# A change to a kernel

A Trainium2 kernel in Tile. Each change is traced through the code before it is run; then its result is given, and at the end why.

## The inputs

From the reference program:

~~~python
D_MODEL = 1024
BATCH = 1
SEQ = 512
DEPTH = 2
N_A = DEPTH // 2
N_B = DEPTH - N_A
HG_HEADS = 8
HG_EXPAND = 128
HG_FDIM = HG_HEADS * HG_EXPAND
HG_HEAD_V = D_MODEL // HG_HEADS
HG_CHUNK = 64
DA_HEADS = 8
DA_HEAD_DIM = D_MODEL // (2 * DA_HEADS)
DA_V_DIM = 2 * DA_HEAD_DIM
DA_QDIM = DA_HEADS * 2 * DA_HEAD_DIM
DA_VDIM_TOTAL = DA_HEADS * DA_V_DIM
Q_BLOCK = 128
REL_BUCKETS = 32
REL_MAX_DIST = 128
D_FF = 2816
CONV_W = 3
EPS = 1e-6
kernel_name = 'yoco_hgrn2_diffattn_convffn'
_drawn_inputs = setup_inputs
def setup_inputs(seed: int = 0) -> dict:
    key = jax.random.key(seed)
    ks = jax.random.split(key, 22)
    def nrm(k, shape, scale):
        return jax.random.normal(k, shape, jnp.float32) * scale
    def gain(k, shape):
        return 1.0 + nrm(k, shape, 0.02)
    D = D_MODEL
    return {
        'x': nrm(ks[0], (BATCH, SEQ, D), 1.0),
        'a_w_in': nrm(ks[1], (N_A, D, 3 * HG_FDIM + HG_HEADS * HG_HEAD_V), D ** -0.5),
        'a_w_out': nrm(ks[2], (N_A, HG_HEADS * HG_HEAD_V, D), (HG_HEADS * HG_HEAD_V) ** -0.5),
        'a_gnorm': gain(ks[3], (N_A, HG_HEADS * HG_HEAD_V)),
        'a_lb_logits': nrm(ks[4], (N_A + 1, HG_FDIM), 0.5),
        'b_w_q': nrm(ks[5], (N_B, D, DA_QDIM), D ** -0.5),
        'b_w_o': nrm(ks[6], (N_B, DA_VDIM_TOTAL, D), DA_VDIM_TOTAL ** -0.5),
        'b_lam_q1': nrm(ks[7], (N_B, DA_HEAD_DIM), 0.1),
        'b_lam_k1': nrm(ks[8], (N_B, DA_HEAD_DIM), 0.1),
        'b_lam_q2': nrm(ks[9], (N_B, DA_HEAD_DIM), 0.1),
        'b_lam_k2': nrm(ks[10], (N_B, DA_HEAD_DIM), 0.1),
        'b_subln': gain(ks[11], (N_B, DA_V_DIM)),
        'kv_norm': gain(ks[12], (D,)),
        'kv_w': nrm(ks[13], (D, DA_QDIM + DA_VDIM_TOTAL), D ** -0.5),
        'rel_table': nrm(ks[14], (REL_BUCKETS, DA_HEADS), 0.5),
        'norm_mix': gain(ks[15], (DEPTH, D)),
        'norm_ffn': gain(ks[16], (DEPTH, D)),
        'ffn_w_up': nrm(ks[17], (DEPTH, D, 2 * D_FF), D ** -0.5),
        'ffn_conv_w': nrm(ks[18], (DEPTH, CONV_W, 2 * D_FF), CONV_W ** -0.5),
        'ffn_conv_b': nrm(ks[19], (DEPTH, 2 * D_FF), 0.02),
        'ffn_w_down': nrm(ks[20], (DEPTH, D_FF, D), D_FF ** -0.5),
        'final_norm': gain(ks[21], (D,)),
    }
def setup_inputs(seed=0):
    import zlib
    import numpy as np
    out = dict(_drawn_inputs(seed))
    spreads = {}
    factors = {'a_gnorm': 4.178,
     'b_lam_k1': 24.272,
     'b_lam_q2': 21.912,
     'b_lam_k2': 33.955,
     'b_subln': 24.53,
     'kv_norm': 4.083,
     'norm_ffn': 2.907,
     'final_norm': 7.537,
     'b_lam_q1': 8.0,
     'ffn_conv_b': 2.777}
    for name, (base, spread) in spreads.items():
        noise = np.random.default_rng([zlib.crc32(name.encode()), seed]).standard_normal(out[name].shape)
        drawn = base * np.exp(spread * noise) if base else spread * noise
        out[name] = __import__('jax').numpy.asarray(drawn.astype(out[name].dtype))
    for name, factor in factors.items():
        out[name] = (out[name] * factor).astype(out[name].dtype)
    return out
~~~

## The kernel

This version passes the check below. Parts that the changes do not touch are left out, as marked.

~~~python
import math
from contextlib import ExitStack
import numpy as np
import concourse.bass as bass
import concourse.tile as tile
from concourse import mybir
from concourse._compat import with_exitstack
F32 = mybir.dt.float32
F32R = mybir.dt.float32r
I32 = mybir.dt.int32
AF = mybir.ActivationFunctionType
ALU = mybir.AluOpType
AX = mybir.AxisListType
PSUM = bass.MemoryType.PSUM
P = 128
T = 512
D = 1024
KD = D // P
NH = 8
# ... lines 20 to 25 stand in the diff
    def enter(self, ctx):
        tc = self.tc
        self.cp = ctx.enter_context(tc.tile_pool(name="const", bufs=1))
        self.wp = ctx.enter_context(tc.tile_pool(name="weights", bufs=3))
# ... lines 30 to 36 stand in the diff
            self.nc.sync.dma_start(t, src)
        return t
    def split(self, x, hi, lo, gain=None):
        nc = self.nc
        if gain is None:
            nc.scalar.copy(hi, x)
            nc.vector.tensor_tensor(lo, x, hi.bitcast(F32), ALU.subtract)
        else:
            nc.scalar.activation(hi, x, AF.Identity, scale=gain)
            nc.vector.scalar_tensor_tensor(lo, x, gain, hi.bitcast(F32), ALU.mult, ALU.subtract)
    def x_split(self, n, g, pool=None):
        pool = pool or self.xp
        g = None if g is None else self.gain(g, n)
        hi = pool.tile([P, T], F32R, tag="xs", name=f"xh{n}", bufs=2 * KD)
        lo = pool.tile([P, T], F32R, tag="xs", name=f"xl{n}", bufs=2 * KD)
        self.split(self.x[n], hi, lo, g)
        return hi, lo
# ... lines 54 to 59 stand in the diff
            self.split(st[:, :width], hi[:, :width], lo[:, :width])
        else:
            for k in range(width // cols):
                c = slice(k * cols, (k + 1) * cols)
                self.split(st[:, c], hi[:, c], lo[:, c], self.gain(gain, k0 + k))
        return hi, lo
    def mm3(self, out, s, m, start, stop):
        mm = self.nc.tensor.matmul
# ... lines 68 to 75 stand in the diff
            j = k - w[2] if len(w) > 2 else k
            c = slice(j * P, (j + 1) * P)
            self.mm3(ps, (hi[:, c], lo[:, c]), xs[k], k == first, k == last)
    def proj_first(self, items, xs, last=KD - 1):
        for ps, w in items:
# ... lines 81 to 86 stand in the diff
            nc.scalar.activation(acc, x, AF.Square)
        else:
            sq = self.sp.tile([P, T], F32, tag="sq", name="sq", bufs=2)
            nc.scalar.activation(sq, x, AF.Square)
            nc.vector.tensor_tensor(acc, acc, sq, ALU.add)
    def rsqrt(self, ms, name):
        v, sp = self.nc.vector, self.sp
        def tmp(dt=F32):
            return sp.tile([P, 4], dt, tag="rs", name=f"rs_{name}", bufs=6)
        i, j = tmp(I32), tmp(I32)
        v.tensor_scalar(i, ms.bitcast(I32), 1, None, ALU.logical_shift_right)
        v.tensor_scalar(j, i, -1.0, float(0x5F3759DF), ALU.mult, ALU.add)
        r = j.bitcast(F32)
        for _ in range(3):
            t, u, rn = tmp(), tmp(), tmp()
            v.scalar_tensor_tensor(t, r, -0.5, ms, ALU.mult, ALU.mult)
            v.tensor_tensor(u, t, r, ALU.mult)
# ... lines 104 to 112 stand in the diff
        nc.vector.tensor_scalar(ms, ss[:, 0:4], 1.0 / n, EPS, ALU.mult, ALU.add)
        rc = sp.tile([P, 4], F32, tag="rcol", name=f"rcol_{name}")
        nc.vector.tensor_copy(rc, self.rsqrt(ms, name))
# ... lines 116 to 149 stand in the diff
            om = hp.tile([P, NH], F32, tag="om", name="om")
            s.activation(lb, dl, AF.Sigmoid)
            s.activation(om, dl, AF.Sigmoid, scale=-1.0)
# ... lines 153 to 156 left out
            oacc = hp.tile([P, T], F32, tag="oacc", name="oacc")
            ys = [(hp.tile([P, T], F32R, tag=f"yh{h}", name=f"yh{h}"),
                   hp.tile([P, T], F32R, tag=f"yl{h}", name=f"yl{h}")) for h in range(NH)]
            def big(tag, name, bufs):
# ... lines 161 to 174 stand in the diff
                        c = slice((k % 4) * 256, (k % 4) * 256 + 256)
                        self.mm3(ps[:, :256], (xs[k][0][:, tk], xs[k][1][:, tk]), (hi[:, c], lo[:, c]),
                                 k == 0, k == KD - 1)
                    s.activation(vt[:, j], ps[:, :256], AF.Identity, scale=rc[:, j:j + 1])
                return vt
            def prep(h, f_ps, q_ps):
                tmp = lambda nm: big("tmp", nm, 4)
                fe = tmp("fe")
                v.tensor_tensor(fe, f_ps, rb, ALU.mult)
                sf, sn = tmp("sf"), tmp("sn")
                s.activation(sf, fe, AF.Sigmoid)
                s.activation(sn, fe, AF.Sigmoid, scale=-1.0)
# ... lines 187 to 193 stand in the diff
                s.activation(sq, qe, AF.Sigmoid)
                r1 = hp.tile([P, 10, P], F32, tag="r1", name="r1", bufs=2)
# ... lines 196 to 202 left out
                v.tensor_tensor(r1[:, 8], r1[:, 9], F4[:, 1], ALU.mult)
                suf = hp.tile([P, 2, P], F32, tag="suf", name="suf")
                tot = hp.tile([P, P], F32, tag="tot", name="tot")
# ... lines 206 to 212 stand in the diff
                v.tensor_tensor(k4v[:, 0:2], kv_[:, 0:2], suf, ALU.mult)
                ks[4] = k4
                r2 = hp.tile([P, 7, 32, 4], F32, tag="r2", name="r2", bufs=1)
# ... lines 216 to 225 left out
                v.tensor_tensor(su2[:, 1], t4[:, 2], t4[:, 3], ALU.mult)
# ... lines 227 to 238 stand in the diff
                    v.tensor_tensor(q16v[:, i_], r2[:, ty], bc4(t4[:, 0]), ALU.mult)
                b, tt = 16, tot16
                while b < 128:
                    n = T // (2 * b)
# ... lines 243 to 249 stand in the diff
                    v.tensor_tensor(half(kn)[:, 0], half(ks[b])[:, 0], bcb(tv[:, 1]), ALU.mult)
# ... lines 251 to 254 left out
                far = hp.tile([P, 3, P], F32, tag="far", name="far")
                q128 = qs[128]
                v.tensor_scalar(far[:, 0], q128[:, 256:384], tt[:, 1:2], None, ALU.mult)
                v.tensor_scalar(far[:, 1], q128[:, 384:512], tt[:, 2:3], None, ALU.mult)
                v.tensor_scalar(far[:, 2], far[:, 1], tt[:, 1:2], None, ALU.mult)
# ... lines 260 to 266 stand in the diff
                    row = slice(32 * g, 32 * g + 32)
                    mm(pa[row, c * P:c * P + 80], ks[1][:, st], r1[:, :, 8 * bk:8 * bk + 8],
# ... lines 269 to 275 stand in the diff
                       qs[16][:, 32 * bk + 16:32 * bk + 32], start=True, stop=True, tile_position=(0, 32 * g))
                for u in range(8):
                    c, g = u // 2, u % 2
                    mm(pb[64 * g:64 * g + 32, 64 + c * 32:96 + c * 32], ks[32][:, 64 * u:64 * u + 32],
                       qs[32][:, 64 * u + 32:64 * u + 64], start=True, stop=True, tile_position=(0, 64 * g))
# ... lines 281 to 287 stand in the diff
                mm(ch(pc, 1), ch(k128, 0), far[:, 0], start=True, stop=True)
                mm(ch(pc, 2), ch(k128, 0), far[:, 2], start=True, stop=True)
# ... lines 290 to 294 left out
                sdv = sdt.rearrange("p c (n i) -> p c i n", i=4)
                mk = self.mask
                p1 = pav[:, :, 0:80].rearrange("p c (y n) -> p c y n", y=10)
                m1 = mk[:, 0:80].rearrange("p (y n) -> p y n", y=10)
# ... lines 299 to 312 stand in the diff
                    row = slice(32 * g, 32 * g + 32)
                    s.copy(sct[row, :, 32 * g:32 * g + 32], sdt[row])
                for g in range(2):
                    row = slice(64 * g, 64 * g + 32)
                    s.copy(sct[row, :, 64 * g + 32:64 * g + 64],
                           pb[row, 64:192].rearrange("p (c o) -> p c o", c=4))
                s.copy(sct[0:64, :, 64:128], pb[0:64, 192:448].rearrange("p (c o) -> p c o", c=4))
# ... lines 320 to 326 stand in the diff
                    n0 = (0, 3, 5)
# ... lines 328 to 330 left out
            def gate(h, g_ps):
                ge, sg = big("tmp", "ge", 4), big("tmp", "sg", 4)
                v.tensor_tensor(ge, g_ps, rb, ALU.mult)
                s.activation(sg, ge, AF.Sigmoid)
# ... lines 335 to 376 stand in the diff
                self.proj(ps, w, ys, range(k0, k0 + wd), 0, kt - 1)
            finish(n, ps)
    def ffn(self, layer, xs, acc, on_tile):
        tc, nc, a = self.tc, self.nc, self.a
# ... lines 381 to 392 stand in the diff
                u = us[count % 3]
# ... lines 394 to 401 left out
            def pair(j, pg, pv):
                cg = conv(pg, j)
                s.activation(cg, cg, AF.Silu)
                cv = conv(pv, KF + j)
# ... lines 406 to 477 stand in the diff
                t = ap.tile([P, T], F32, tag=tag, name=tag)
                v.tensor_tensor(t, ps, by, ALU.mult)
                return t
            def values(qt):
# ... lines 482 to 488 stand in the diff
                        c = slice((k % 4) * 256, (k % 4) * 256 + 256)
                        self.mm3(ps[:, :256], (xkv[k][0][:, tk], xkv[k][1][:, tk]), (hi[:, c], lo[:, c]),
                                 k == 0, k == KD - 1)
                    s.activation(vt[:, j], ps[:, :256], AF.Identity, scale=rc[:, j:j + 1])
# ... lines 493 to 574 stand in the diff
    with ExitStack() as ctx:
# ... lines 576 to 583 stand in the diff
            def on_tile(n):
                if g is not None:
# ... lines 586 to 600 stand in the diff
        t.ffn(0, xs, acc, nxt[2])
        if stop == "x2":
            return dump()
        xs, acc, nxt = nxt[0], nxt[1], stage(4)
# ... lines 605 to 607 left out
        xs, acc, nxt = nxt[0], nxt[1], stage(None)
# ... lines 609 to 619 stand in the diff
    k, n = w.shape
    return np.ascontiguousarray(w.reshape(k // P, P, n // P, P).transpose(2, 1, 0, 3).reshape(n // P, P, k))
# ... lines 622 to 641 left out
    rel = 128 - (np.arange(384) - 127)
# ... lines 643 to 646 left out
    hot = np.zeros((32, 384), np.float32)
# ... lines 648 to 651 left out
    neg = np.broadcast_to(np.where(rel >= 0, 0, -1e30).astype(np.float32), (NH, 384))
    return hot, np.ascontiguousarray(neg)
def pack(i):
    hot, neg = t5_buckets()
# ... lines 656 to 659 left out
    d = {
        "x_t": np.ascontiguousarray(i["x"][0].T).reshape(KD, P, T),
        "w_fqg": fqg,
        "w_i": by_quarter(iv),
# ... lines 664 to 674 stand in the diff
        "w_down": np.stack([by_tile(w) for w in i["ffn_w_down"]]),
# ... lines 676 to 685 stand in the diff
def kernel(**inputs):
# ... lines 687 to 698 left out
~~~

## The check

Each version is built for the chip and then run in the instruction-level simulator with its race detector on. The run must end, and the outputs must be finite and agree with the reference within bounds. A version can fail by a data race, a semaphore race, a deadlock, NaN or inf, wrong values, a read of memory that it has not written, or a refusal by the build. The simulator fills memory that was never written with NaN and refuses most reads of bytes that still belong to an earlier tile. Tile gives a tile its slot at its first write; tiles of one tag take their slots in the order in which the code first writes them, while other ready work may be reordered; a deadlock over slots is found when the kernel is built. The race detector takes semaphore waits and drains, with what follows from them, as order. Queue order serves between TensorE's matmuls and transposes, except in the row-tile case below; on another engine it does not order a compute instruction's write after an earlier compute instruction's read, whatever the distance. It also counts as data races, when nothing orders them, two engines on one PSUM bank and 32-partition quadrant, reads included; two matmuls from different row tiles of one tiling mode into one bank and quadrant; and two Pool instructions in which different Q7 cores both read or both write the same 16 partitions, the cores being counted from each operand's start partition. A wait on an engine's compute instruction covers its earlier compute instructions. Most reads of SBUF or PSUM bytes last written under another tensor's name are refused, padding included.

## Change 1, to the kernel above

~~~diff
--- before.py
+++ after.py
@@ -20,6 +20,7 @@
 DFF = 2816
 KF = DFF // P
 EPS = 1e-6
+KB, QB = 6, 3
 class Trunk:
     def __init__(self, tc, a, o):
         self.tc, self.nc, self.a, self.o = tc, tc.nc, a, o
@@ -30,7 +31,6 @@
         self.xp = ctx.enter_context(tc.tile_pool(name="xsplit", bufs=2 * KD))
         self.sp = ctx.enter_context(tc.tile_pool(name="small", bufs=2))
         self.dp = ctx.enter_context(tc.tile_pool(name="scratch", bufs=1, space=bass.MemoryType.DRAM))
-        self.ps = ctx.enter_context(tc.tile_pool(name="psum", bufs=1, space=PSUM))
     def const(self, shape, name, src=None, dt=F32):
         t = self.cp.tile(shape, dt, tag=name, name=name)
         if src is not None:
@@ -54,6 +54,8 @@
     def weights(self, src, width=1024, gain=None, k0=0, cols=P):
         st = self.wp.tile([P, 1024], F32, tag="wst", name="wst", bufs=3)
         self.nc.sync.dma_start(st[:, :width], src)
+        return self.weight_parts(st, width, gain, k0, cols)
+    def weight_parts(self, st, width=1024, gain=None, k0=0, cols=P):
         hi = self.wp.tile([P, 1024], F32R, tag="whi", name="whi")
         lo = self.wp.tile([P, 1024], F32R, tag="wlo", name="wlo")
         if gain is None:
@@ -68,8 +70,12 @@
         mm(out, s[0], m[0], start=start, stop=False)
         mm(out, s[0], m[1], start=False, stop=False)
         mm(out, s[1], m[0], start=False, stop=stop)
-    def bank(self, tag, bufs):
-        return self.ps.tile([P, T], F32, tag=tag, name=tag, bufs=bufs)
+    def banks(self, ctx, name, **tags):
+        self.ps = ctx.enter_context(self.tc.tile_pool(name=f"ps_{name}", bufs=1, space=PSUM, reuse_waits="tile"))
+        self.tags = tags
+    def bank(self, tag="mm"):
+        n, size = self.tags[tag]
+        return self.ps.tile([P, size * T], F32, tag=tag, name=tag, bufs=n)
     def proj(self, ps, w, xs, ks, first=0, last=KD - 1):
         hi, lo = w[0], w[1]
         for k in ks:
@@ -81,6 +87,10 @@
             self.proj(ps, w, xs, range(last))
         for ps, w in items:
             self.proj(ps, w, xs, [last])
+    def proj_across(self, items, xs):
+        for k in range(KD):
+            for ps, w in items:
+                self.proj(ps, w, xs, [k])
     def sq_add(self, acc, x, first):
         nc = self.nc
         if first:
@@ -104,9 +114,9 @@
             v.scalar_tensor_tensor(rn, u, 1.5, r, ALU.add, ALU.mult)
             r = rn
         return r
-    def rstd(self, acc, name, n=D):
+    def rstd(self, acc, name, n=D, tag="mm"):
         nc, sp = self.nc, self.sp
-        ss = self.bank("mm", 4)
+        ss = self.bank(tag)
         for c in range(4):
             nc.tensor.matmul(ss[:, c:c + 1], acc[:, c * P:(c + 1) * P], self.ones[:, 0:1], start=True, stop=True)
         ms = sp.tile([P, 4], F32, tag="rms", name=f"rms_{name}")
@@ -116,34 +126,44 @@
         dg = sp.tile([P, 4, P], F32, tag="rdiag", name=f"rdiag_{name}", bufs=1)
         for c in range(4):
             nc.vector.tensor_scalar(dg[:, c], self.ident, rc[:, c:c + 1], None, ALU.mult)
-        rb_ps = self.bank("mm", 4)
+        rb_ps = self.bank(tag)
         nc.tensor.matmul(rb_ps, self.ones, dg.rearrange("p c t -> p (c t)"), start=True, stop=True)
         rb = sp.tile([P, T], F32, tag="rbc", name=f"rbc_{name}")
         nc.scalar.copy(rb, rb_ps)
-        return rb, rc
+        return rb, rc, rb_ps
     def setup(self):
         nc, a = self.nc, self.a
-        self.ident = self.const([P, P], "ident", a["c_ident"])
+        self.gains = self.cp.tile([P, 7, KD], F32, tag="gains", name="gains")
+        nc.scalar.dma_start(self.gains, a["gains"])
+        self.x = [self.const([P, T], f"x{n}") for n in range(KD)]
         self.ones = self.const([P, P], "ones")
         nc.gpsimd.memset(self.ones, 1.0)
-        self.eps = self.const([P, 1], "eps")
-        nc.gpsimd.memset(self.eps, EPS)
-        self.gains = self.const([P, 7, KD], "gains", a["gains"])
-        self.mask = self.const([P, 144], "mask", a["c_mask"], I32)
-        self.lbl = self.const([P, 2, NH], "lbl", a["lb"])
-        self.x = [self.const([P, T], f"x{n}") for n in range(KD)]
-        self.cw = self.const([P, 2, 3, 2 * KF], "cw", a["conv_w"])
-        self.cb = self.const([P, 2, 2 * KF], "cb", a["conv_b"])
-        self.subg = self.const([P, 1], "subg", a["subln"])
-        self.bias_vector()
+    def setup_rest(self):
+        nc, a = self.nc, self.a
+        pk = self.cp.tile([P, 497], F32, tag="pack", name="pack")
+        nc.scalar.dma_start(pk, a["pack"])
+        self.ident = pk[:, 0:128]
+        self.lbl = pk[:, 128:144].rearrange("p (r h) -> p r h", r=2)
+        self.cw = pk[:, 144:408].rearrange("p (l i n) -> p l i n", l=2, i=3)
+        self.cb = pk[:, 408:496].rearrange("p (l n) -> p l n", l=2)
+        self.subg = pk[:, 496:497]
+        self.mask = self.cp.tile([P, 144], I32, tag="mask", name="mask")
+        nc.scalar.dma_start(self.mask, a["c_mask"])
     def gain(self, which, n):
         return self.gains[:, which, n:n + 1]
-    def hgrn(self, xs, acc, on_tile):
+    def hgrn(self, start, xs, acc, on_tile):
         tc, nc, a, sp = self.tc, self.nc, self.a, self.sp
         v, s = nc.vector, nc.scalar
         with ExitStack() as ctx:
             hp = ctx.enter_context(tc.tile_pool(name="hgrn", bufs=1))
-            rb, rc = self.rstd(acc, "n0")
+            self.banks(ctx, "hgrn", mm=(4, 1), at=(4, 1))
+            f_w, q_w = start
+            f_ps, q_ps = self.bank(), self.bank()
+            self.proj_across([(f_ps, f_w), (q_ps, q_w)], xs)
+            self.setup_rest()
+            for n in range(KD):
+                self.sq_add(acc, self.x[n], n == 0)
+            rb, rc, _ = self.rstd(acc, "n0", tag="at")
             dl = hp.tile([P, NH], F32, tag="dl", name="dl")
             v.tensor_tensor(dl, self.lbl[:, 0], self.lbl[:, 1], ALU.subtract)
             lb = hp.tile([P, NH], F32, tag="lb", name="lb")
@@ -161,14 +181,14 @@
                 return hp.tile([P, T], F32, tag=tag, name=name, bufs=bufs)
             def project(n):
                 w = self.weights(a["w_fqg"][n])
-                ps = self.bank("mm", 4)
+                ps = self.bank("mm")
                 self.proj(ps, w, xs, range(KD))
                 return ps
             def values(qt):
                 ws = [self.weights(a["w_i"][qt, hf]) for hf in range(2)]
                 vt = hp.tile([P, 4, 256], F32, tag="vt", name="vt", bufs=2)
                 for j in range(4):
-                    ps = self.bank("mm", 4)
+                    ps = self.bank("mm")
                     tk = slice(j * P, (j + 1) * P)
                     for k in range(KD):
                         hi, lo = ws[k // 4]
@@ -187,7 +207,7 @@
                 F = big("F", "F", 1)
                 v.tensor_scalar(F, sf, om[:, h:h + 1], lb[:, h:h + 1], ALU.mult, ALU.add)
                 ks = {}
-                ks[1] = big("K", "k1", 5)
+                ks[1] = big("K", "k1", KB)
                 v.tensor_scalar(ks[1], sn, om[:, h:h + 1], None, ALU.mult)
                 qe, sq = tmp("qe"), tmp("sq_")
                 v.tensor_tensor(qe, q_ps, rb, ALU.mult)
@@ -206,7 +226,7 @@
                 v.tensor_tensor(suf[:, 1], F4[:, 2], F4[:, 3], ALU.mult)
                 v.tensor_tensor(suf[:, 0], F4[:, 1], suf[:, 1], ALU.mult)
                 v.tensor_tensor(tot, F4[:, 0], suf[:, 0], ALU.mult)
-                k4 = big("K", "k4", 5)
+                k4 = big("K", "k4", KB)
                 kv_, k4v = by4(ks[1]), by4(k4)
                 s.copy(k4v[:, 3], kv_[:, 3])
                 v.tensor_tensor(k4v[:, 2], kv_[:, 2], F4[:, 3], ALU.mult)
@@ -227,12 +247,12 @@
                 v.tensor_tensor(su2[:, 0], t4[:, 1], su2[:, 1], ALU.mult)
                 v.tensor_tensor(tot16, t4[:, 0], su2[:, 0], ALU.mult)
                 by16 = lambda t: t.rearrange("p (n i o) -> p i n o", i=4, o=4)
-                k16 = big("K", "k16", 5)
+                k16 = big("K", "k16", KB)
                 s.copy(by16(k16)[:, 3], by16(k4)[:, 3])
                 v.tensor_tensor(by16(k16)[:, 2], by16(k4)[:, 2], bc4(t4[:, 3]), ALU.mult)
                 v.tensor_tensor(by16(k16)[:, 0:2], by16(k4)[:, 0:2], bc4(su2), ALU.mult)
                 ks[16] = k16
-                qs = {16: big("Q", "q16", 3)}
+                qs = {16: big("Q", "q16", QB)}
                 q16v = by16(qs[16])
                 s.copy(q16v[:, 0], r2[:, 0])
                 for i_, ty in ((1, 1), (2, 4), (3, 6)):
@@ -243,7 +263,7 @@
                     tv = tt.rearrange("p (n h) -> p h n", h=2)
                     half = lambda t: t.rearrange("p (n h o) -> p h n o", h=2, o=b)
                     bcb = lambda t: t.unsqueeze(2).broadcast_to([P, n, b])
-                    qn, kn = big("Q", f"q{2 * b}", 3), big("K", f"k{2 * b}", 5)
+                    qn, kn = big("Q", f"q{2 * b}", QB), big("K", f"k{2 * b}", KB)
                     s.copy(half(qn)[:, 0], half(qs[b])[:, 0])
                     v.tensor_tensor(half(qn)[:, 1], half(qs[b])[:, 1], bcb(tv[:, 0]), ALU.mult)
                     s.copy(half(kn)[:, 1], half(ks[b])[:, 1])
@@ -260,7 +280,7 @@
                 return r1, r2, qs, ks, far
             def intra(h, vt, r1, r2, qs, ks, far):
                 mm = nc.tensor.matmul
-                pa = self.bank("at", 4)
+                pa = self.bank("at")
                 for bk in range(16):
                     c, g = bk // 4, bk % 4
                     st = slice(32 * bk, 32 * bk + 32)
@@ -269,7 +289,7 @@
                        start=True, stop=True, tile_position=(0, 32 * g))
                     mm(pa[row, c * P + 80:c * P + 128], ks[4][:, st], r2[:, 1:7, 2 * bk:2 * bk + 2, :],
                        start=True, stop=True, tile_position=(0, 32 * g))
-                pb = self.bank("at", 4)
+                pb = self.bank("at")
                 for bk in range(16):
                     c, g = bk // 4, bk % 4
                     mm(pb[32 * g:32 * g + 32, c * 16:c * 16 + 16], ks[16][:, 32 * bk:32 * bk + 32],
@@ -281,7 +301,7 @@
                 for c in range(4):
                     mm(pb[0:64, 192 + c * 64:256 + c * 64], ks[64][:, P * c:P * c + 64],
                        qs[64][:, P * c + 64:P * c + 128], start=True, stop=True, tile_position=(0, 0))
-                pc, pd = self.bank("at", 4), self.bank("at", 4)
+                pc, pd = self.bank("at"), self.bank("at")
                 ch = lambda t, c: t[:, c * P:(c + 1) * P]
                 q128, k128 = qs[128], ks[128]
                 mm(ch(pc, 0), ch(k128, 0), ch(q128, 1), start=True, stop=True)
@@ -299,14 +319,17 @@
                 p2 = pav[:, :, 80:128].rearrange("p c (y n o) -> p c y n o", y=6, o=4)
                 m2 = mk[:, 80:128].rearrange("p (y n o) -> p y n o", y=6, o=4)
                 sd16 = sdt.rearrange("p c (n i o) -> p c i n o", i=4, o=4)
-                for c in range(4):
-                    v.copy_predicated(sdv[:, c], m1[:, 0:4], p1[:, c, 0:4])
-                    v.copy_predicated(sdv[:, c, 1:4], m1[:, 4:9:2], p1[:, c, 4:9:2])
-                    v.copy_predicated(sdv[:, c, 2:4], m1[:, 5:8:2], p1[:, c, 5:8:2])
-                    v.copy_predicated(sdv[:, c, 3], m1[:, 9], p1[:, c, 9])
-                    v.copy_predicated(sd16[:, c, 1:4], m2[:, 0:3], p2[:, c, 0:3])
-                    v.copy_predicated(sd16[:, c, 2:4], m2[:, 3:5], p2[:, c, 3:5])
-                    v.copy_predicated(sd16[:, c, 3], m2[:, 5], p2[:, c, 5])
+                def put(dst, m, src):
+                    m = m.unsqueeze(1).broadcast_to([P, 4] + list(m.shape)[1:])
+                    v.copy_predicated(dst, m, src)
+                put(sdv[:, :, 0:4], m1[:, 0:4], p1[:, :, 0:4])
+                put(sdv[:, :, 1:4], m1[:, 4:9:2], p1[:, :, 4:9:2])
+                put(sdv[:, :, 2:4], m1[:, 5:8:2], p1[:, :, 5:8:2])
+                put(sdv[:, :, 3], m1[:, 9], p1[:, :, 9])
+                for n in range(2):
+                    put(sd16[:, :, 1:4, n], m2[:, 0:3, n], p2[:, :, 0:3, n])
+                    put(sd16[:, :, 2:4, n], m2[:, 3:5, n], p2[:, :, 3:5, n])
+                    put(sd16[:, :, 3, n], m2[:, 5, n], p2[:, :, 5, n])
                 m16 = mk[:, 128:144].unsqueeze(1).broadcast_to([P, 4, 16])
                 v.copy_predicated(sdt[:, :, 16:32], m16, pb[:, 0:64].rearrange("p (c o) -> p c o", c=4))
                 for g in range(4):
@@ -320,7 +343,7 @@
                 sco = hp.tile([P, 6, P], F32, tag="sco", name="sco")
                 v.tensor_copy(sco[:, 0:4], pc.rearrange("p (c o) -> p c o", c=4))
                 s.copy(sco[:, 4:6], pd[:, 0:256].rearrange("p (c o) -> p c o", c=2))
-                po = self.bank("at", 4)
+                po = self.bank("at")
                 vh = lambda j: vt[:, j, (h % 2) * P:(h % 2 + 1) * P]
                 for j in range(4):
                     mm(ch(po, j), vh(j), sct[:, j], start=True, stop=(j == 0))
@@ -335,42 +358,58 @@
                 gg = big("gg", "gg", 2)
                 v.tensor_tensor(gg, ge, sg, ALU.mult)
                 return gg
-            def readout(h, po, gg):
+            def keep(h, po):
+                o = big("o", "o", 2)
+                self.sq_add(oacc, po, h == 0)
+                s.copy(o, po)
+                return o
+            def readout(h, o, gg):
                 y = big("tmp", "y", 4)
-                self.sq_add(oacc, po, h == 0)
-                v.scalar_tensor_tensor(y, po, self.gain(6, h), gg, ALU.mult, ALU.mult)
+                v.scalar_tensor_tensor(y, o, self.gain(6, h), gg, ALU.mult, ALU.mult)
                 self.split(y, *ys[h])
+            vt, pr, o = {}, {}, {}
             for h in range(NH):
-                f_ps = project(3 * h)
-                q_ps = project(3 * h + 1)
-                pr = prep(h, f_ps, q_ps)
+                if h:
+                    f_ps, q_ps = project(3 * h), project(3 * h + 1)
+                pr[h] = prep(h, f_ps, q_ps)
                 if h % 2 == 0:
-                    vt = values(h // 2)
-                g_ps = project(3 * h + 2)
-                gg = gate(h, g_ps)
-                po = intra(h, vt, *pr)
-                readout(h, po, gg)
-            rb2, _ = self.rstd(oacc, "o")
+                    vt[h // 2] = values(h // 2)
+                if h:
+                    o[h - 1] = keep(h - 1, intra(h - 1, vt[(h - 1) // 2], *pr.pop(h - 1)))
+                if h > 1:
+                    readout(h - 2, o[h - 2], gate(h - 2, project(3 * h - 4)))
+                if h == 2:
+                    self.bias_vector()
+            gg = [gate(h, project(3 * h + 2)) for h in (NH - 2, NH - 1)]
+            readout(NH - 2, o[NH - 2], gg[0])
+            o[NH - 1] = keep(NH - 1, intra(NH - 1, vt[3], *pr.pop(NH - 1)))
+            readout(NH - 1, o[NH - 1], gg[1])
+            memo = []
+            def rb2():
+                if not memo:
+                    memo.append(self.rstd(oacc, "o", tag="at")[0])
+                return memo[0]
             self.residual(a["w_ao"], ys, KD, on_tile, rb2, True)
-    def residual(self, w_src, ys, kt, on_tile, rb=None, late=False):
-        nc, v = self.nc, self.nc.vector
+    def residual(self, w_src, ys, kt, on_tile, rb=None, late=False, extra=()):
+        v = self.nc.vector
         def finish(n, ps):
             if rb is not None:
                 t = self.sp.tile([P, T], F32, tag="res", name="res", bufs=1)
-                v.tensor_tensor(t, ps, rb, ALU.mult)
+                v.tensor_tensor(t, ps, rb(), ALU.mult)
                 v.tensor_tensor(self.x[n], self.x[n], t, ALU.add)
             else:
                 v.tensor_tensor(self.x[n], self.x[n], ps, ALU.add)
             on_tile(n)
         n0 = 0
         if late:
-            n0 = 3
-            items = [(self.bank("mm", 4), self.weights(w_src[n])) for n in range(n0)]
+            banks = [self.bank() for _ in range(self.tags["mm"][0] - 1)] + list(extra)
+            n0 = min(len(banks), 3)
+            items = [(banks[n], self.weights(w_src[n])) for n in range(n0)]
             self.proj_first(items, ys, kt - 1)
             for n in range(n0):
                 finish(n, items[n][0])
         for n in range(n0, KD):
-            ps = self.bank("mm", 4)
+            ps = self.bank()
             for k0 in range(0, kt, 8):
                 wd = min(8, kt - k0)
                 w = self.weights(w_src[n, :, k0 * P:(k0 + wd) * P], wd * P) + (k0,)
@@ -381,12 +420,13 @@
         v, s = nc.vector, nc.scalar
         with ExitStack() as ctx:
             fp = ctx.enter_context(tc.tile_pool(name=f"ffn{layer}", bufs=1, reuse_waits="tile"))
+            self.banks(ctx, f"ffn{layer}", mm=(8, 1))
             us = [fp.tile([P, T + 2], F32, tag=f"u{i}", name=f"u{i}") for i in range(3)]
             for u in us:
                 nc.gpsimd.memset(u[:, 0:2], 0.0)
             hid = [(fp.tile([P, T], F32R, tag=f"hh{j}", name=f"hh{j}"),
                     fp.tile([P, T], F32R, tag=f"hl{j}", name=f"hl{j}")) for j in range(KF)]
-            rb, _ = self.rstd(acc, f"f{layer}")
+            rb, _, _ = self.rstd(acc, f"f{layer}")
             count = 0
             def conv(ps, n):
                 nonlocal count
@@ -406,72 +446,69 @@
                 v.tensor_tensor(cv, cv, cg, ALU.mult)
                 self.split(cv, *hid[j])
             up = a["w_up"][layer]
-            first = [(self.bank("mm", 4), self.weights(up[n])) for n in range(3)]
+            first = [(self.bank("mm"), self.weights(up[n])) for n in range(3)]
             self.proj_first(first, xs)
-            ps3 = self.bank("mm", 4)
+            ps3 = self.bank("mm")
             self.proj(ps3, self.weights(up[3]), xs, range(KD))
             pair(0, first[0][0], first[1][0])
             pair(1, first[2][0], ps3)
             for j in range(2, KF):
                 pp = []
                 for n in (2 * j, 2 * j + 1):
-                    ps = self.bank("mm", 4)
+                    ps = self.bank("mm")
                     self.proj(ps, self.weights(up[n]), xs, range(KD))
                     pp.append(ps)
                 pair(j, *pp)
             self.residual(a["w_down"][layer], hid, KF, on_tile)
     def bias_vector(self):
-        with self.tc.tile_pool(name="bias", bufs=1) as bp:
-            self._bias_vector(bp)
-    def _bias_vector(self, bp):
         nc, a = self.nc, self.a
-        def tmp(shape, name, src=None):
-            t = bp.tile(shape, F32, tag=name, name=name)
-            if src is not None:
-                nc.sync.dma_start(t, src)
-            return t
-        tab = tmp([32, NH], "tab", a["rel_table"])
-        hot = tmp([32, 384], "hot", a["c_hot"])
-        neg = tmp([NH, 384], "neg", a["c_neg"])
-        ps = self.bank("at", 4)
-        nc.tensor.matmul(ps[:NH, :384], tab, hot, start=True, stop=True)
-        u = tmp([NH, 384], "bvec")
-        nc.vector.tensor_tensor(u, ps[:NH, :384], neg, ALU.add)
+        tab = self.sp.tile([P, T], F32, tag="sq", name="btab", bufs=2)
+        nc.scalar.dma_start(tab[0:32, 0:NH + 384], a["rel"])
+        u = self.sp.tile([P, T], F32, tag="sq", name="bvec", bufs=2)
+        nc.scalar.dma_start(u[0:NH, 0:384], a["c_neg"])
+        ps = self.bank("at")
+        nc.tensor.matmul(ps[:NH, :384], tab[0:32, 0:NH], tab[0:32, NH:NH + 384], start=True, stop=True)
+        nc.vector.tensor_tensor(u[0:NH, 0:384], u[0:NH, 0:384], ps[:NH, :384], ALU.add)
         self.bdram = self.dp.tile([NH, 384], F32, tag="bdram", name="bdram")
-        nc.sync.dma_start(self.bdram, u)
-        lm = tmp([64, 4], "lam", a["lam"])
-        pr = tmp([64, 2], "lamp")
-        nc.vector.tensor_tensor(pr, lm[:, 0:4:2], lm[:, 1:4:2], ALU.mult)
-        pl = self.bank("at", 4)
-        nc.tensor.matmul(pl[:, 0:2], self.ones[0:64, :], pr, start=True, stop=True)
-        e = tmp([P, 2], "lame")
-        nc.scalar.activation(e, pl[:, 0:2], AF.Exp)
-        self.lam = self.const([P, 2, 4], "lamc")
-        nc.gpsimd.memset(self.lam[:, 0], 1.0)
-        d = tmp([P, 1], "lamd")
-        nc.vector.tensor_tensor(d, e[:, 1:2], e[:, 0:1], ALU.subtract)
-        for i in range(4):
-            nc.vector.tensor_scalar(self.lam[:, 1, i:i + 1], d, -LAMBDA_INIT, None, ALU.add)
+        nc.sync.dma_start(self.bdram, u[0:NH, 0:384])
     def attention(self, xkv, acc, on_tile):
         tc, nc, a = self.tc, self.nc, self.a
         v, s = nc.vector, nc.scalar
         mm = nc.tensor.matmul
         with ExitStack() as ctx:
             ap = ctx.enter_context(tc.tile_pool(name="attn", bufs=2, reuse_waits="tile"))
-            rb, rc = self.rstd(acc, "n1")
-            rbq = ap.tile([P, T], F32, tag="rbq", name="rbq", bufs=1)
-            v.tensor_scalar(rbq, rb, 0.125, None, ALU.mult)
-            nb = ap.tile([P, NH, 256], F32, tag="nb", name="nb", bufs=1)
+            self.banks(ctx, "attn", mm=(2, 1), sc=(2, 2), ot=(2, 1))
             anti = ap.tile([P, P], F32, tag="anti", name="anti", bufs=1)
             nc.sync.dma_start(anti, a["c_anti"])
-            for h0 in range(0, NH, 2):
-                hk = ap.tile([P, 2, 256], F32, tag="hk", name="hk", bufs=2)
+            nb = ap.tile([P, NH, 256], F32, tag="nb", name="nb", bufs=1)
+            def bias(h0):
+                hk = ap.tile([P, 2, 256], F32, tag="pm", name="hk")
                 for i in range(2):
                     row = self.bdram[h0 + i, 0:256]
                     nc.sync.dma_start(hk[:, i], bass.AP(row.tensor, row.offset, [[1, P], [1, 256]]))
-                pb = self.bank("at", 4)
+                pb = self.bank("ot")
                 mm(pb, anti, hk.rearrange("p i x -> p (i x)"), start=True, stop=True)
                 s.copy(nb[:, h0:h0 + 2].rearrange("p i x -> p (i x)"), pb)
+            def minus_lambda():
+                lm = ap.tile([64, 4], F32, tag="lm", name="lm", bufs=1)
+                nc.sync.dma_start(lm, a["lam"])
+                pr = ap.tile([64, 2], F32, tag="lmp", name="lmp", bufs=1)
+                v.tensor_tensor(pr, lm[:, 0:4:2], lm[:, 1:4:2], ALU.mult)
+                pl = self.bank("ot")
+                mm(pl[:, 0:2], self.ones[0:64, :], pr, start=True, stop=True)
+                e = ap.tile([P, 2], F32, tag="lme", name="lme", bufs=1)
+                s.activation(e, pl[:, 0:2], AF.Exp)
+                d = ap.tile([P, 1], F32, tag="lmd", name="lmd", bufs=1)
+                v.tensor_tensor(d, e[:, 1:2], e[:, 0:1], ALU.subtract)
+                lam = ap.tile([P, 1], F32, tag="lam", name="lam", bufs=1)
+                v.tensor_scalar(lam, d, -LAMBDA_INIT, None, ALU.add)
+                return lam
+            kq_w = [self.weights(a["w_kq"][n], gain=2 + n) for n in range(2)]
+            items = [(self.bank(), w) for w in kq_w]
+            self.proj_first(items, xkv)
+            rb, rc, _ = self.rstd(acc, "n1", tag="ot")
+            rbq = ap.tile([P, T], F32, tag="rbq", name="rbq", bufs=1)
+            v.tensor_scalar(rbq, rb, -0.125, None, ALU.mult)
             ys = [(ap.tile([P, T], F32R, tag=f"yh{h}", name=f"yh{h}", bufs=1),
                    ap.tile([P, T], F32R, tag=f"yl{h}", name=f"yl{h}", bufs=1)) for h in range(NH)]
             def evac(ps, by, tag):
@@ -482,7 +519,7 @@
                 ws = [self.weights(a["w_v"][qt, hf], gain=2, k0=4 * hf, cols=256) for hf in range(2)]
                 vt = ap.tile([P, 4, 256], F32, tag="vt", name="vt")
                 for j in range(4):
-                    ps = self.bank("mm", 4)
+                    ps = self.bank()
                     tk = slice(j * P, (j + 1) * P)
                     for k in range(KD):
                         hi, lo = ws[k // 4]
@@ -493,82 +530,76 @@
                 return vt
             def head(h, kt, qt, vt):
                 sums = ap.tile([P, 2, 4], F32, tag="sums", name="sums")
-                coef = ap.tile([P, 2, 4], F32, tag="coef", name="coef")
-                po = self.bank("at", 4)
+                r0 = ap.tile([P, 4], F32, tag="r0", name="r0")
+                po = self.bank("ot")
+                ms = ap.tile([P, 4], F32, tag="oms", name="oms")
                 for i in range(4):
                     n = (i + 1) * P
-                    near = slice(max(0, n - 256), n)
-                    nw = near.stop - near.start
-                    p = []
+                    far = max(0, n - 256)
+                    sc = self.bank("sc").rearrange("p (c x) -> p c x", c=2)
                     for c in range(2):
                         row = slice(64 * c, 64 * c + 64)
-                        sc = self.bank("at", 4)
-                        mm(sc[:, :n], qt[row, i * P:(i + 1) * P], kt[row, 0:n], start=True, stop=True)
-                        st = ap.tile([P, 4], F32, tag="stat", name="stat", bufs=4)
-                        init = -3e38
-                        if near.start:
-                            v.tensor_reduce(st[:, 0:1], sc[:, 0:near.start], AX.X, ALU.max)
-                            init = st[:, 0:1]
-                        sn = ap.tile([P, 256], F32, tag="sn", name="sn", bufs=2)
-                        v.tensor_tensor_reduce(sn[:, :nw], sc[:, near], nb[:, h, 256 - nw:], 1.0, init,
-                                               ALU.add, ALU.max, st[:, 1:2])
-                        v.tensor_scalar(st[:, 2:3], st[:, 1:2], -1.0, None, ALU.mult)
-                        pt = ap.tile([P, T], F32, tag="p", name="p", bufs=4)
-                        if near.start:
-                            s.activation(pt[:, 0:near.start], sc[:, 0:near.start], AF.Exp, bias=st[:, 2:3],
-                                         accum_out=st[:, 3:4])
-                            s.activation(pt[:, near], sn[:, :nw], AF.Exp, bias=st[:, 2:3], accum_out=st[:, 0:1])
-                            v.tensor_tensor(sums[:, c, i:i + 1], st[:, 0:1], st[:, 3:4], ALU.add)
-                        else:
-                            s.activation(pt[:, near], sn[:, :nw], AF.Exp, bias=st[:, 2:3],
-                                         accum_out=sums[:, c, i:i + 1])
-                        p.append(pt)
-                    v.reciprocal(coef[:, :, i], sums[:, :, i])
-                    v.tensor_tensor(coef[:, 1, i:i + 1], coef[:, 1, i:i + 1], self.lam[:, 1, i:i + 1], ALU.mult)
-                    t = ap.tile([P, T], F32, tag="pm", name="pm", bufs=2)
-                    v.tensor_scalar(t[:, :n], p[1][:, :n], coef[:, 1, i:i + 1], None, ALU.mult)
-                    at = ap.tile([P, T], F32, tag="attn", name="attn", bufs=2)
-                    v.scalar_tensor_tensor(at[:, :n], p[0][:, :n], coef[:, 0, i:i + 1], t[:, :n], ALU.mult, ALU.add)
-                    pt_ = self.bank("at", 4)
+                        mm(sc[:, c, :n], qt[row, i * P:(i + 1) * P], kt[row, 0:n], start=True, stop=True)
+                    st = ap.tile([P, 2, 2], F32, tag="stat", name="stat", bufs=4)
+                    if far:
+                        v.tensor_reduce(st[:, :, 0], sc[:, :, 0:far], AX.X, ALU.min)
+                    pt = ap.tile([P, 2, T], F32, tag="p", name="p", bufs=2)
+                    for c in range(2):
+                        v.tensor_tensor_reduce(sc[:, c, far:n], sc[:, c, far:n], nb[:, h, 256 - n + far:], 1.0,
+                                               st[:, c, 0:1] if far else 3e38, ALU.add, ALU.min, st[:, c, 1:2])
+                        s.activation(pt[:, c, :n], sc[:, c, :n], AF.Exp, bias=st[:, c, 1:2], scale=-1.0,
+                                     accum_out=sums[:, c, i:i + 1])
+                    r1 = ap.tile([P, 2], F32, tag="r1", name="r1", bufs=4)
+                    v.reciprocal(r1[:, 0:1], sums[:, 1, i:i + 1])
+                    v.scalar_tensor_tensor(r1[:, 1:2], sums[:, 0, i:i + 1], r1[:, 0:1], lam, ALU.mult, ALU.mult)
+                    at = ap.tile([P, T], F32, tag="pm", name="at")
+                    v.scalar_tensor_tensor(at[:, :n], pt[:, 1, :n], r1[:, 1:2], pt[:, 0, :n], ALU.mult, ALU.add)
+                    tp = self.bank("ot")
                     for j in range(i + 1):
-                        nc.tensor.transpose(pt_[:, j * P:(j + 1) * P], at[:, j * P:(j + 1) * P], self.ident)
-                    aT = ap.tile([P, T], F32, tag="aT", name="aT", bufs=2)
-                    s.copy(aT[:, :n], pt_[:, :n])
+                        nc.tensor.transpose(tp[:, j * P:(j + 1) * P], at[:, j * P:(j + 1) * P], self.ident)
+                    aT = ap.tile([P, T], F32, tag="aT", name="aT")
+                    s.copy(aT[:, :n], tp[:, :n])
+                    oi = slice(i * P, (i + 1) * P)
                     for j in range(i + 1):
-                        mm(po[:, i * P:(i + 1) * P], aT[:, j * P:(j + 1) * P],
+                        mm(po[:, oi], aT[:, j * P:(j + 1) * P],
                            vt[:, j, (h % 2) * P:(h % 2 + 1) * P], start=(j == 0), stop=(j == i))
-                sq = self.sp.tile([P, T], F32, tag="sq", name="sq", bufs=2)
-                s.activation(sq, po, AF.Square)
-                ms = ap.tile([P, 4], F32, tag="oms", name="oms")
-                v.tensor_reduce(ms, sq.rearrange("p (i x) -> p i x", i=4), AX.X, ALU.add)
+                    v.reciprocal(r0[:, i:i + 1], sums[:, 0, i:i + 1])
+                    sq = self.sp.tile([P, T], F32, tag="sq", name="sq", bufs=2)
+                    s.activation(sq[:, :P], po[:, oi], AF.Square, scale=r0[:, i:i + 1], accum_out=ms[:, i:i + 1])
                 me = ap.tile([P, 4], F32, tag="ome", name="ome")
                 v.tensor_scalar(me, ms, 1.0 / P, EPS, ALU.mult, ALU.add)
-                r = self.rsqrt(me, "o")
+                r = ap.tile([P, 4], F32, tag="or", name="or")
+                v.tensor_tensor(r, r0, self.rsqrt(me, "o"), ALU.mult)
                 on = ap.tile([P, T], F32, tag="on", name="on")
                 for i in range(4):
-                    c = slice(i * P, (i + 1) * P)
-                    s.activation(on[:, c], po[:, c], AF.Identity, scale=r[:, i:i + 1])
-                pt_ = self.bank("at", 4)
+                    oi = slice(i * P, (i + 1) * P)
+                    s.activation(on[:, oi], po[:, oi], AF.Identity, scale=r[:, i:i + 1])
+                tp = self.bank("ot")
                 for i in range(4):
-                    c = slice(i * P, (i + 1) * P)
-                    nc.tensor.transpose(pt_[:, c], on[:, c], self.ident)
-                self.split(pt_, *ys[h], self.subg2)
-            first = [(self.bank("mm", 4), self.weights(a["w_kq"][0], gain=2))]
-            self.proj_first(first, xkv)
+                    oi = slice(i * P, (i + 1) * P)
+                    nc.tensor.transpose(tp[:, oi], on[:, oi], self.ident)
+                self.split(tp, *ys[h], self.subg2)
             for h in range(NH):
-                if h == 0:
-                    kp = first[0][0]
+                if h:
+                    kp = self.bank()
+                    self.proj(kp, self.weights(a["w_kq"][2 * h], gain=2), xkv, range(KD))
+                    qp = self.bank()
+                    self.proj(qp, self.weights(a["w_kq"][2 * h + 1], gain=3), xkv, range(KD))
                 else:
-                    kp = self.bank("mm", 4)
-                    self.proj(kp, self.weights(a["w_kq"][2 * h], gain=2), xkv, range(KD))
-                kt = evac(kp, rb, "kt")
-                qp = self.bank("mm", 4)
-                self.proj(qp, self.weights(a["w_kq"][2 * h + 1], gain=3), xkv, range(KD))
-                qt = evac(qp, rbq, "qt")
+                    kp, qp = items[0][0], items[1][0]
+                kt, qt = evac(kp, rb, "kt"), evac(qp, rbq, "qt")
                 if h % 2 == 0:
                     vt = values(h // 2)
+                if h == 0:
+                    lam = minus_lambda()
+                    for h0 in range(0, NH, 2):
+                        bias(h0)
                 head(h, kt, qt, vt)
-            self.residual(a["w_o"], ys, KD, on_tile, None, True)
+            extra = []
+            for _ in range(2):
+                b2 = self.bank("sc")
+                extra += [b2[:, 0:T], b2[:, T:2 * T]]
+            self.residual(a["w_o"], ys, KD, on_tile, None, True, extra)
 LAMBDA_INIT = 0.8 - 0.6 * math.exp(-0.3 * 1)
 def build(tc, a, o, stop=None):
     nc = tc.nc
@@ -576,8 +607,6 @@
         t = Trunk(tc, a, o)
         t.enter(ctx)
         t.setup()
-        t.subg2 = t.const([P, 1], "subg2")
-        nc.vector.tensor_scalar(t.subg2, t.subg, 1.0 - LAMBDA_INIT, None, ALU.mult)
         def stage(g):
             acc = t.sp.tile([P, T], F32, tag="acc", name="acc")
             xs = []
@@ -586,15 +615,22 @@
                     xs.append(t.x_split(n, None if g == "plain" else g))
                 t.sq_add(acc, t.x[n], n == 0)
             return xs, acc, on_tile
-        xs, acc, on_tile = stage(0)
+        xs, acc, _ = stage(0)
+        raw = []
         for n in range(KD):
             nc.sync.dma_start(t.x[n], a["x_t"][n])
-            on_tile(n)
+            xs.append(t.x_split(n, 0))
+            if n in (0, 3):
+                w = t.wp.tile([P, 1024], F32, tag="wst", name="wst", bufs=3)
+                nc.sync.dma_start(w, a["w_fqg"][len(raw)])
+                raw.append(t.weight_parts(w))
         def dump():
             for n in range(KD):
                 nc.sync.dma_start(o["out_t"][n], t.x[n])
         nxt = stage(1)
-        t.hgrn(xs, acc, nxt[2])
+        t.hgrn(raw, xs, acc, nxt[2])
+        t.subg2 = t.const([P, 1], "subg2")
+        nc.vector.tensor_scalar(t.subg2, t.subg, 1.0 - LAMBDA_INIT, None, ALU.mult)
         if stop == "x1":
             return dump()
         xs, acc, nxt = nxt[0], nxt[1], stage("plain")
@@ -609,11 +645,17 @@
         t.ffn(1, xs, acc, nxt[2])
         if stop == "x4":
             return dump()
-        rb, _ = t.rstd(nxt[1], "fin")
+        t.banks(ctx, "end", mm=(2, 1))
+        rb, _, rb_ps = t.rstd(nxt[1], "fin")
         for n in range(KD):
-            y = t.sp.tile([P, T], F32, tag="sq", name="fin")
-            nc.vector.scalar_tensor_tensor(y, t.x[n], t.gain(5, n), rb, ALU.mult, ALU.mult)
-            nc.sync.dma_start(o["out_t"][n], y)
+            y = t.xp.tile([P, T], F32, tag="xs", name="fin", bufs=2 * KD)
+            if n in (2, 5):
+                g = t.xp.tile([P, T], F32, tag="xs", name="fing", bufs=2 * KD)
+                nc.scalar.activation(g, t.x[n], AF.Identity, scale=t.gain(5, n))
+                nc.gpsimd.tensor_tensor(y, g, rb, ALU.mult)
+            else:
+                nc.vector.scalar_tensor_tensor(y, t.x[n], t.gain(5, n), rb_ps, ALU.mult, ALU.mult)
+            (nc.sync if n % 2 else nc.scalar).dma_start(o["out_t"][n], y)
 def columns(vec):
     return np.ascontiguousarray(vec.reshape(-1, P).T)
 def by_tile(w):
@@ -664,11 +706,12 @@
         "w_ao": by_tile(i["a_w_out"][0]),
         "gains": np.stack([columns(t) for t in (i["norm_mix"][0], i["norm_ffn"][0], i["kv_norm"], i["norm_mix"][1],
                                                 i["norm_ffn"][1], i["final_norm"], i["a_gnorm"][0])], 1),
-        "lb": np.stack([columns(i["a_lb_logits"][0]), columns(i["a_lb_logits"][1])], 1),
-        "conv_w": np.ascontiguousarray(i["ffn_conv_w"].reshape(2, 3, 2 * KF, P).transpose(3, 0, 1, 2)),
-        "conv_b": np.ascontiguousarray(i["ffn_conv_b"].reshape(2, 2 * KF, P).transpose(2, 0, 1)),
-        "subln": i["b_subln"][0].reshape(P, 1),
-        "rel_table": i["rel_table"],
+        "pack": np.concatenate([
+            np.eye(P, dtype=np.float32), columns(i["a_lb_logits"][0]), columns(i["a_lb_logits"][1]),
+            i["ffn_conv_w"].reshape(2, 3, 2 * KF, P).transpose(3, 0, 1, 2).reshape(P, -1),
+            i["ffn_conv_b"].reshape(2, 2 * KF, P).transpose(2, 0, 1).reshape(P, -1),
+            i["b_subln"][0].reshape(P, 1)], 1),
+        "rel": np.concatenate([i["rel_table"], hot], 1),
         "lam": np.stack([i[k][0] for k in ("b_lam_q1", "b_lam_k1", "b_lam_q2", "b_lam_k2")], 1),
         "w_up": np.stack([by_tile(w).reshape(2, KF, P, D).transpose(1, 0, 2, 3).reshape(2 * KF, P, D)
                           for w in i["ffn_w_up"]]),
@@ -676,10 +719,8 @@
         "w_kq": np.stack([by_tile(i["kv_w"][:, :D]), by_tile(i["b_w_q"][0])], 1).reshape(16, P, D),
         "w_v": by_quarter(i["kv_w"][:, D:]),
         "w_o": by_tile(i["b_w_o"][0]),
-        "c_hot": hot,
         "c_neg": neg,
-        "c_anti": np.ascontiguousarray(np.eye(P, dtype=np.float32)[::-1]),
-        "c_ident": np.eye(P, dtype=np.float32),
+        "c_anti": np.ascontiguousarray(-np.eye(P, dtype=np.float32)[::-1]),
         "c_mask": score_mask(),
     }
     return d
~~~

### Trace

1. Hunks in order.
   - `KB, QB = 6, 3`. The global PSUM pool goes; `banks()` opens one per phase: hgrn mm 4 + at 4, ffn mm 8, attn mm 2 + sc 2x2 + ot 2, end mm 2.
   - `weight_parts` is split out of `weights`; `proj_across` is added; `rstd` takes a tag and returns `rb_ps` too.
   - `setup`/`setup_rest`: constants come from one `pack` tile of 497 columns.
   - `hgrn`: first f/q projections come from `start`; K has 6 slots; copy_predicated is batched by `put`; `keep` and tag `o` are added; intra(h-1) now follows prep(h); `rb2` is lazy.
   - `residual`: `rb()` and `extra` banks. `bias_vector`: uses the `sq` tag. Attention: negated scores, `sc` two banks wide, delayed normalisation.
   - `build`: interleaved loads; the tail uses `xs` slots, GpSimd and `rb_ps`. `pack()` changes to match.

2. PSUM sizes. hgrn 4+4 = 8 banks; ffn 8; attn 2 + 2·2 + 2 = 8; end 2. `t.banks(ctx, "end", ...)` comes after `t.ffn(1, ...)` has left its ExitStack, so 8 and 2 are never open together. `on_tile` calls only `x_split` and `sq_add`, so no bank is requested between phases.

3. `pack` columns: 128 + 8 + 8 = 144; 2·3·44 = 264 gives 408; 2·44 = 88 gives 496; 1 gives 497. The slices match. Is `ident` read early? The first reader is `rstd(acc, "n0")`, after `self.setup_rest()`. `subg2` reads `t.subg` after `t.hgrn`. `rel` is 8 + 384 = 392 columns, as is `tab[0:32, 0:NH + 384]`.

4. First projections. `raw` takes two of three `wst`, `whi` and `wlo` slots; `proj_across` fills two mm banks over k = 0..7 with `first=0, last=7`. All 16 `xs` tiles are live, as bufs=16 allows. The discarded `on_tile` had called `sq_add`; the loop in `hgrn` restores it before `rstd`.

5. Can the shifted loop deadlock? One prep writes six K tiles (1, 4, 16, 32, 64, 128) and four Q tiles (16, 32, 64, 128).
   - h=0: q128(0) is the fourth Q tile and needs q16(0) free. That takes the `ks[16]`/`qs[16]` matmuls of intra(0) and the q32 computation. Those matmuls need pa(0), pb(0) and tiles already written, nothing of prep(1), so they are ready work and may move up.
   - h=1: k1(1) needs k1(0) free, hence pa(0). r2(1), one slot, also needs pa(0). k16(1) needs pb(0). q16(1) needs q32(0); q64(1) needs q128(0), hence pc/pd(0) and far. far(1) needs far(0).
   - q128(1) needs q16(1), hence pb(1). Tag `at` orders pa, pb, pc, pd, po of head 0 before pa(1). po(0) needs sct, sco and vt[0], none from prep(1).
   Every edge points to an earlier head or an earlier level, so no cycle.

6. Slots around it. `o` has 2: o(2) at h=3 waits for readout(0), coded at h=2. At the end o(7) needs o(5), read at h=7. `vt` has 2: vt[1] is written at h=2 before intra(1) reads vt[0], vt[2] at h=4 before intra(3) reads vt[1]. `gg` holds gg(6) and gg(7) together, exactly 2. r1(2) needs r1(0), gone after intra(0). At h=2 `btab` and `bvec` take both `sq` slots after keep(1)'s use; their readers need no later `sq`.

7. Space in hgrn, in bytes. Constants: x 16384, ones 512, gains 224, pack 1988, mask 576, subg2 4: 19688. Weights 9·4096 = 36864. xs 32768. small: acc 4096, sq 4096, rdiag 2048, rbc 4096, res 2048, plus about 200. Subtotal about 105900.
   hgrn: ys 32768, oacc 2048, tmp 8192, F 2048, K 12288, Q 6144, r1 10240, r2 3584, suf 1024, tot 512, far 1536, vt 8192, gg 4096, o 4096, sct 4096, sco 3072, sdt 1024: 104960. Small level tiles add several hundred. Total near 211600 against about 208 KiB. It fits by about 1,200 bytes; some lines are left out.

8. `put` shapes. `sdv[:, :, 1:4]` is [128,4,3,8]; `m1[:, 4:9:2]` is [128,3,8], broadcast to [128,4,3,8]; p1 is the same. `sd16[:, :, 1:4, n]` is [128,4,3,4], as are mask and source. The split on n keeps three free dimensions. Level order is preserved.

9. `residual`. hgrn: 3 banks, n0 = 3. Attention: 1 mm + 4 halves = 5, so n0 = 3 uses the mm tile and both halves of the first `b2`. The second `b2` is never written, so it takes no slot. The halves are separate banks, so reading one while TensorE fills the other does not collide. `rb()` first runs inside finish(0), on `at` banks, while mm holds the items.

10. Score banks. The two matmuls use row tiles 0 and 64. Do they meet in one bank? `size * T` is 1024 floats = 4096 bytes, so `sc[:, 0]` and `sc[:, 1]` are whole separate banks. The Trainium skill's PSUM page makes unordered writes from two row tiles of one tiling mode into one bank and quadrant an error; here the banks differ. Slot reuse waits for the exps.

11. Score arithmetic. `rbq` is -0.125·rb and `c_anti` is negated, so sc holds -(score + bias); masked entries are +1e30. min gives -max; `scale=-1.0, bias=st` gives exp(score - max). i=0: n=128, far=0, bias columns 128..255, init 3e38. i=2: n=384, far=128, columns 0..255. i=3: far=256. The in-place `tensor_tensor_reduce` reads one PSUM tensor and SBUF `nb`, which meets the Trainium skill's one-PSUM-input limit for VectorE, and writes fp32.

12. Normalisation. `lam` is e1 - e0 - init = -lambda; r1 = s0/s1·(-lambda); `at` = p0 + p1·r1; times r0 = 1/s0 is the former result. Square with scale r0 sums (po·r0)² over 128; `r` = r0·rsqrt scales po. `lam` is assigned at h=0 before `head`.

13. `ot` has two slots. First writes run tp(0), po, tp(1)...: `po` is requested first but written only after tp(0) is evacuated into aT. po keeps one slot, the tps take turns in the other. ScalarE reads po block i while block i+1 is due from TensorE: same tensor, so the tracked bank dependency serializes them.

14. Tail. `rb_ps` stays live, read by ScalarE's copy and six VectorE products; each product has one PSUM input. GpSimd's `tensor_tensor(y, g, rb, ...)` touches SBUF only, starting at partition 0 for every operand, so each core keeps its own partitions. The 10 new `xs` tiles fit 16 slots.

15. Weighing. No race, shape or value fault was found. The riskiest access is the first write of q128(h), which waits for the matmuls of pb(h), and of r2(h), which waits for those of pa(h-1), all coded later; these matmuls need only earlier tiles, which closes it. The space margin is the other doubt. The forecast is a pass.

Verdict before the run: it passes the check (chance of passing: 77 in 100).

### Result

The version passed the check.

## Why change 1 passed

A near version deadlocked:

~~~text
DeadlockException: Deadlock detected!
Tile mm_5996 (needed by I-5997, InstMatmult from kernel.py::121) is waiting for a slot of tag 'mm' (without tag= or offset=, a tile's tag is its name) of pool 'ps_attn' (bufs=2); all of that tag's slots are held by mm_5946, mm_5947.
Tile whi_6415 (needed by I-6417, InstActivation from kernel.py::45) is waiting for a slot of tag 'whi' (without tag= or offset=, a tile's tag is its name) of pool 'weights' (bufs=3); all of that tag's slots are held by whi_6060, whi_6072, whi_6370.
[cut]
~~~

From that version to this one:

~~~diff
--- before.py
+++ after.py
@@ -115,7 +115,7 @@
             r = rn
         return r
-    def rstd(self, acc, name, n=D):
+    def rstd(self, acc, name, n=D, tag="mm"):
         nc, sp = self.nc, self.sp
-        ss = self.bank("mm")
+        ss = self.bank(tag)
         for c in range(4):
             nc.tensor.matmul(ss[:, c:c + 1], acc[:, c * P:(c + 1) * P], self.ones[:, 0:1], start=True, stop=True)
@@ -127,5 +127,5 @@
         for c in range(4):
             nc.vector.tensor_scalar(dg[:, c], self.ident, rc[:, c:c + 1], None, ALU.mult)
-        rb_ps = self.bank("mm")
+        rb_ps = self.bank(tag)
         nc.tensor.matmul(rb_ps, self.ones, dg.rearrange("p c t -> p (c t)"), start=True, stop=True)
         rb = sp.tile([P, T], F32, tag="rbc", name=f"rbc_{name}")
@@ -164,5 +164,5 @@
             for n in range(KD):
                 self.sq_add(acc, self.x[n], n == 0)
-            rb, rc, _ = self.rstd(acc, "n0")
+            rb, rc, _ = self.rstd(acc, "n0", tag="at")
             dl = hp.tile([P, NH], F32, tag="dl", name="dl")
             v.tensor_tensor(dl, self.lbl[:, 0], self.lbl[:, 1], ALU.subtract)
@@ -388,5 +388,5 @@
             def rb2():
                 if not memo:
-                    memo.append(self.rstd(oacc, "o")[0])
+                    memo.append(self.rstd(oacc, "o", tag="at")[0])
                 return memo[0]
             self.residual(a["w_ao"], ys, KD, on_tile, rb2, True)
@@ -507,5 +507,5 @@
             items = [(self.bank(), w) for w in kq_w]
             self.proj_first(items, xkv)
-            rb, rc, _ = self.rstd(acc, "n1")
+            rb, rc, _ = self.rstd(acc, "n1", tag="ot")
             rbq = ap.tile([P, T], F32, tag="rbq", name="rbq", bufs=1)
             v.tensor_scalar(rbq, rb, -0.125, None, ALU.mult)
~~~

The place most easily broken is the start of `attention`. `items = [(self.bank(), w) for w in kq_w]` takes both slots of `mm=(2, 1)`. Those two tiles are freed only by `evac(kp, rb, "kt")` and `evac(qp, rbq, "qt")`, which need `rb`; `rb` comes from `rstd`, which itself asks for two banks, `ss` and `rb_ps`.

In the near version `rstd` always called `self.bank("mm")`. The message fits: `mm_5996` is `ss`, since by the hunk's numbers line 121 is the matmul that writes it; it waits in pool `ps_attn` (bufs=2) while `mm_5946` and `mm_5947`, the two items and the only earlier `mm` tiles of that pool, hold every slot. The blocked `whi_6415` is likely a consequence further down.

Here `self.rstd(acc, "n1", tag="ot")` takes both banks from `ot=(2, 1)`. `ss` is first written before `rb_ps`, and no `ot` tile at that point depends on the items, so `rb` is produced and the items drain.

The deciding rule comes from the code and the message: a tile whose release needs a result must not hold all the slots which that result needs. The hgrn phase had `mm=(4, 1)`: two first projections, or three late items, left at least one slot, so `"at"` there was not what the message turned on. The near version built no program, so nothing reached a chip.

The trace in hindsight. The forecast was right, but no step reached the spot the near version broke at. Step 9 noted that `rstd` runs "on `at` banks, while mm holds the items" for hgrn, where four `mm` slots left one spare; the attention call, where two items fill both `mm` slots, was never traced. Step 13 followed `ot` only through `po` and `tp`, leaving out `ss` and `rb_ps`. Step 15 ranked q128 and r2 as the riskiest writes. The pass settles, for the checker, that the slot order of step 5 builds and that the space of step 7, which rested partly on left-out lines, fits.

To carry over. When a change issues matmuls ahead of the statistic that scales their results, count the PSUM slots they hold until that statistic exists, and check that the banks the statistic needs come from slots they do not fill, in each phase with its own counts.
